# A change to a kernel

A Trainium2 kernel in raw Bass. Each change is traced through the code before it is run; then its result is given, and at the end why.

## The inputs

From the reference program:

~~~python
D_MODEL = 1024
BATCH = 1
SEQ = 128
DEPTH = 1
DEC_BATCH = 1
DEC_SEQ = 1024
PAST_LEN = 128
GRID_W = 64
POS_BASE = 10000.0
EPS = 1e-6
N_MOD = 6
N_DIR = 2
D_MIX = D_MODEL
D_ML = D_MIX // 2
N_ML_HEADS = 4
ML_HEAD = D_ML // N_ML_HEADS
ML_CHUNK = 64
N_GATE = N_DIR * 2 * N_ML_HEADS
D_RG = D_MIX - D_ML
N_RG_BLOCKS = 8
RG_BLOCK = D_RG // N_RG_BLOCKS
RG_C = 8.0
CONV_W = 4
CONV_PAD_LEFT = 2
D_IN = 4 * D_ML + N_GATE + 2 * D_RG
N_EXPERTS = 64
TOP_K = 8
N_GROUPS = 8
TOPK_GROUPS = 4
D_EXPERT = 256
D_SHARED = 256
ROUTED_SCALE = 2.5
MOE_BLOCK = 128
kernel_name = 'hybrid_mlstm_rglru_moe_diffusion_step'
~~~

The reference program's inputs, by name, type and shape:

~~~text
x_prompt: float32 [1, 128, 1024]
x_sample: float32 [1, 1024, 1024]
c: float32 [1, 1024]
state_mlstm_C: float32 [1, 1, 2, 4, 128, 128]
state_mlstm_n: float32 [1, 1, 2, 4, 128]
state_mlstm_m: float32 [1, 1, 2, 4]
state_rglru_h: float32 [1, 1, 2, 512]
c_ctx: float32 [1024]
w_ada: float32 [1, 1024, 6144]
b_ada: float32 [1, 6144]
norm1: float32 [1, 1024]
w_in: float32 [1, 1024, 3088]
mlstm_gate_bias: float32 [1, 2, 2, 4]
mlstm_norm: float32 [1, 512]
rg_conv_w: float32 [1, 4, 512]
rg_conv_b: float32 [1, 512]
rg_wa: float32 [1, 2, 8, 64, 64]
rg_ba: float32 [1, 2, 512]
rg_wx: float32 [1, 2, 8, 64, 64]
rg_bx: float32 [1, 2, 512]
rg_lambda: float32 [1, 2, 512]
rg_norm: float32 [1, 512]
w_out: float32 [1, 1024, 1024]
norm2: float32 [1, 1024]
router_w: float32 [1, 1024, 64]
router_bias: float32 [1, 64]
exp_w1: float32 [1, 64, 1024, 256]
exp_w3: float32 [1, 64, 1024, 256]
exp_w2: float32 [1, 64, 256, 1024]
shared_w1: float32 [1, 1024, 256]
shared_w3: float32 [1, 1024, 256]
shared_w2: float32 [1, 256, 1024]
norm_final: float32 [1024]
~~~

## The kernel

This version passes the check below. Parts that the changes do not touch are left out, as marked.

~~~python
from contextlib import ExitStack
import concourse.bass as bass
from concourse import mybir
F32 = mybir.dt.float32
BF16 = mybir.dt.bfloat16
F32R = mybir.dt.float32r
I32 = mybir.dt.int32
ALU = mybir.AluOpType
ACT = mybir.ActivationFunctionType
AX = mybir.AxisListType.X
P = 128
D = 1024
KT = D // P
NCTX, NLAT = 128, 1024
N = NCTX + NLAT
NT = N // P
SPANS = [(0, NCTX), (NCTX, 512), (NCTX + 512, 512)]
SEGS = [(0, NCTX), (NCTX, NLAT)]
H = 4
DML = H * P
DRG = D - DML
RT = DRG // P
QC, KC, VC, OC, GC = 0, DML, 2 * DML, 3 * DML, 4 * DML
XC, RC = GC + 16, GC + 16 + DRG
EPS = 1e-6
BIG = 1e30
NE, NGRP, DE = 64, 8, 256
# ... lines 28 to 32 left out
WSLOT = 3
NW = 3
# ... lines 35 to 40 stand in the diff
C_ONE = C_SEL + H * P
C_TOK = C_ONE + P
# ... lines 43 to 47 left out
def shape_constants():
# ... lines 49 to 71 left out
    slots = c[:, C_TAB:C_END].view(np.int32).reshape(P, NCOL, 2)
# ... lines 73 to 85 stand in the diff
    loads = [
# ... lines 87 to 106 left out
class Ring:
    def __init__(self, eng, banks, done, free):
        self.eng, self.banks, self.done, self.free, self.n = eng, banks, done, free, 0
    def fill(self):
        if self.n >= len(self.banks):
            self.eng.wait_ge(self.free, self.n - len(self.banks) + 1)
        return self.banks[self.n % len(self.banks)]
    def filled(self, ins):
        ins.then_inc(self.done, 1)
        self.n += 1
    def drain(self):
        self.eng.wait_ge(self.done, self.n + 1)
        return self.banks[self.n % len(self.banks)]
# ... lines 120 to 133 stand in the diff
    with ExitStack() as ctx:
        sb = lambda name, shape, dt=F32: ctx.enter_context(nc.sbuf_tensor(name, shape, dt))
        sem = lambda name: ctx.enter_context(nc.semaphore(name))
# ... lines 137 to 151 left out
        ss, rs = sb("ss1", [P, NT]), sb("rs1", [P, NT])
# ... lines 153 to 158 left out
        GS = N // 3
# ... lines 160 to 166 stand in the diff
        small = small_loads(a, m)
        m.ld_all = 16 * (len(small) - 1)
        TAKE = [[0, 1], [2, 3], [4, 5], [6, 7, 8]]
        group = {t: g for g, tiles in enumerate(TAKE) for t in tiles}
# ... lines 171 to 184 left out
        def _(sp):
            for j in range(NG):
                if j >= NA:
                    sp.wait_ge(full, jobs_before["mod", j - NA] + 1)
# ... lines 189 to 203 left out
        def _(pool):
# ... lines 205 to 220 left out
        def _(pe):
# ... lines 222 to 279 left out
        def _(act):
# ... lines 281 to 296 left out
            def modulate(k):
                for s, (t0, nt) in enumerate(SEGS):
                    ins = act.activation(m.hnT[:, k, t0:t0 + nt], m.hnT[:, k, t0:t0 + nt], ACT.Identity,
                                         scale=sc_col[:, k, s:s + 1], bias=sh_col[:, k, s:s + 1])
                ins.then_inc(done_act, 1)
            for kind, t in seq:
                if kind == "mod":
# ... lines 304 to 306 left out
                    ring.drained(act.activation(mrow[t][:, 256:512], bank[32:34, 0:256], ACT.Copy))
                else:
                    if t == TAKE[group[t]][0]:
                        squares(group[t])
                    for half in range(2):
                        bank = ring.drain()
                        ring.drained(act.activation(m.hnT[:, 4 * half:4 * half + 4, t * P:(t + 1) * P],
                                                    bank[:, :].rearrange("p (k n) -> p k n", k=4), ACT.Copy))
            act.wait_ge(free, total)
# ... lines 316 to 320 left out
            for j in range(3):
                act.activation(g16[:, j * GS:(j + 1) * GS], gate_bank[32 * j:32 * j + 16, 0:GS], ACT.Identity,
# ... lines 323 to 329 stand in the diff
            dve.tensor_tensor(m.ccs[:, :, :].rearrange("p k s -> p s k"), m.cc[:, :, :], cct[:, :, :], ALU.mult).then_inc(silu_c, 1)
            dve.wait_ge(s_cst, 16)
            dve.tensor_copy(pick_row.rearrange("r (c q) -> r c q", q=64),
                            m.ident[0:16, 0:16].unsqueeze(2).to_broadcast([16, 16, 64])).then_inc(pick_set, 1)
            def position(t):
                dve.wait_ge(s_x[group[t]], 16 * len(TAKE[group[t]]))
                if t == 0:
                    dve.sem_inc(x_pos, 1)
# ... lines 338 to 342 left out
                dve.tensor_tensor(x[t][:, 512:1024], x[t][:, 512:1024], posc, ALU.add).then_inc(x_pos, 1)
            def norm(t):
                if t >= 2:
                    dve.wait_ge(full, jobs_before["turn", t - 2] + 2)
                dve.tensor_scalar(hn[t % 2][:, :], x[t][:, :], rs[:, t:t + 1], None, ALU.mult).then_inc(x_hn, 1)
# ... lines 348 to 376 left out
def stage_rglru(nc, a, o, m):
    with ExitStack() as ctx:
        sb = lambda name, shape, dt=F32: ctx.enter_context(nc.sbuf_tensor(name, shape, dt))
        sem = lambda name: ctx.enter_context(nc.semaphore(name))
# ... lines 381 to 383 left out
        aa, (tr, ti), hb = m.rms, m.gt, m.hb
# ... lines 385 to 402 left out
        s_bada, s_mods = sem("ld_bada2"), [sem(f"st_mods2_{j}") for j in range(2)]
# ... lines 404 to 410 stand in the diff
        lam_a, lam_d = sem("lam_exp"), sem("lam_ready")
# ... lines 412 to 420 left out
        def _(sp):
            sp.dma_start(m.table, a["consts"][:, C_TAB:C_END].bitcast(I32).rearrange("p (c w) -> p c w", w=2)).then_inc(m.s_table, 16)
# ... lines 423 to 428 left out
            sp.wait_ge(dir_done, 2 * RT)
# ... lines 430 to 434 left out
        def _(pool):
# ... lines 436 to 462 left out
        def _(pe):
# ... lines 464 to 515 left out
            for i in range(RT):
# ... lines 517 to 530 left out
                if i == ROWS_AT:
                    pe.wait_ge(row_a, 6)
                    pe.wait_ge(row_d, 6)
                    for j0 in range(0, 2 * NT, 4):
                        bank = ring.fill()
                        for j in range(j0, min(j0 + 4, 2 * NT)):
                            mm = pe.transpose(bank[:, (j - j0) * P:(j - j0 + 1) * P], rows[:, j // NT, (j % NT) * P:(j % NT + 1) * P], m.ident)
                        ring.filled(mm)
                    bank = ring.fill()
                    ring.filled(pe.matmul(bank[:, 0:H * 2 * NT], m.ones[0:H, :], decd[:, :, :, :].rearrange("p h d c -> p (h d c)"),
                                          start=True, stop=True))
            gr(RT - 1)
            squares(RT - 1)
# ... lines 544 to 550 stand in the diff
            def xr(i):
# ... lines 552 to 555 left out
                for t0, nt in SPANS:
# ... lines 557 to 559 left out
                    ring.drained(act.activation(xrp[:, at:at + nt], bank[:, 0:nt], ACT.Copy))
            def exp_rows(q):
                if q < 3:
                    src = mx[:, :, :] if q == 2 else rows[32 * (q + 1):32 * (q + 1) + H, :, :]
                    act.activation(rows[32 * (q + 1):32 * (q + 1) + H, :, :], src, ACT.Exp, scale=-1.0 if q == 2 else 1.0).then_inc(row_a, 1)
                if q == 2:
                    act.activation(dec[:, :, :], dec[:, :, :], ACT.Exp).then_inc(row_a, 1)
            def gr(i, beside=None):
                for j, (t0, nt) in enumerate(SPANS):
# ... lines 569 to 571 left out
                    ring.drained(act.activation(m.yT[:, i, t0:t0 + nt], bank[:, 0:nt], ACT.Copy))
# ... lines 573 to 589 left out
            for i in range(RT):
# ... lines 591 to 617 left out
                if i == ROWS_AT:
                    for j0 in range(0, 2 * NT, 4):
                        nj = min(4, 2 * NT - j0)
                        bank = ring.drain()
                        ring.drained(act.activation(m.cols[:, j0:j0 + nj, :, :].rearrange("p j q h -> p (j q) h"),
                                                    bank[:, 0:nj * P].rearrange("p (q x) -> p q x", x=32)[:, :, 0:H], ACT.Copy))
                    bank = ring.drain()
                    ring.drained(act.activation(m.decb[:, :, :, :].rearrange("p h d c -> p (h d c)"), bank[:, 0:H * 2 * NT], ACT.Copy))
            gr(RT - 1)
            squares(RT - 1)
            act.wait_ge(sq_used, RT)
            for j, (t0, nt) in enumerate(SPANS):
# ... lines 630 to 636 stand in the diff
            link(dve.tensor_scalar(lp[:, :], lz[:, :], 2.0, None, ALU.add))
# ... lines 638 to 651 left out
            def conv_tile(i):
                dve.wait_ge(free, NJ_TILE * i + 3 - (6 if i else 0) + (extra(i)))
                for s, (t0, nt) in enumerate(SEGS):
                    for j in range(4):
# ... lines 656 to 659 left out
                        else:
                            ins = dve.scalar_tensor_tensor(xc[:, t0:t0 + nt], src, wj, xc[:, t0:t0 + nt], ALU.mult, ALU.add)
# ... lines 662 to 670 left out
            def rg_dir(i, d):
# ... lines 672 to 689 left out
                if d:
                    link(ins)
                    ins = dve.tensor_tensor(y, y, hb[:, :], ALU.add)
# ... lines 693 to 738 left out
def stage_mlstm(nc, a, o, m):
    with ExitStack() as ctx:
        sb = lambda name, shape, dt=F32: ctx.enter_context(nc.sbuf_tensor(name, shape, dt))
        sem = lambda name: ctx.enter_context(nc.semaphore(name))
        wg, hbuf = m.wg, m.hbuf
        qT, kT = sb("qT", [P, H, N]), sb("kT", [P, H, N])
        v = sb("v", [P, NT, H, P + 1])
# ... lines 746 to 765 stand in the diff
        for j in range(1, NT):
            order += [(0, j), (1, NT - j)]
        met, units = set(), []
        for d, c in order:
# ... lines 770 to 782 stand in the diff
        @block.sync
        def _(sp):
            for g, c0 in enumerate(groups):
# ... lines 786 to 789 left out
                sp.dma_start(buf(g)[:, :, :], w_in[:, :, c0:c0 + 256]).then_inc(s_w[(RG_GROUPS + g) % NW], 16)
                if g == 3:
                    for d in range(2):
                        sp.dma_start(S[:, 1, d, :, 0:P], a["state_mlstm_C"][0, 0, d].rearrange("h d e -> d h e")).then_inc(s_state, 16)
                        sp.dma_start(S[:, 1, d, :, P:P + 1], a["state_mlstm_n"][0, 0, d].rearrange("h (d o) -> d h o", o=1),
                                     allow_slow_non_contiguous=True).then_inc(s_state, 16)
            sp.wait_ge(unit_done, 2)
            for d in range(2):
# ... lines 798 to 804 stand in the diff
                    sp.dma_start(wg[j][:, :, :].rearrange("p k n -> p (k n)")[:, i * D:(i + 1) * D],
                                 m.mods[i:i + 1, part * D:(part + 1) * D].to_broadcast([P, D])).then_inc(m.s_in, 16)
            sp.wait_ge(s_out, 64)
        @block.gpsimd
# ... lines 809 to 814 stand in the diff
            def used():
                pe.wait_ge(full, ring.n)
                pe.sem_inc(w_used, 1)
            for mt in range(2 * H):
                g = mt // 2
                if mt % 2 == 0:
                    landed(pe, g)
                for t0, nt in SPANS:
# ... lines 823 to 826 left out
                    ring.filled(mm)
                if mt % 2:
                    used()
            def token_major(g, t):
                bank = ring.fill()
                for j in range(2):
                    for k in range(KT):
# ... lines 834 to 854 stand in the diff
                    if n >= 0:
# ... lines 856 to 861 left out
                    bank = ring.fill()
# ... lines 863 to 865 left out
                if 0 <= n < U:
# ... lines 867 to 875 left out
                    pe.wait_ge(keys, n + 1)
# ... lines 877 to 887 stand in the diff
            ring = Ring(act, m.ring, full, free)
            def square(i):
                if i >= 2:
                    act.wait_ge(gelu_out, i - 1)
                act.activation(m.gt[i % 2], m.yT[:, i, :], ACT.Square).then_inc(gelu_sq, 1)
            def tanh(i):
                act.wait_ge(gelu_in, i + 1)
                act.activation(m.gt[i % 2], m.gt[i % 2], ACT.Tanh, scale=0.7978845608028654).then_inc(gelu_a, 1)
# ... lines 896 to 898 left out
            for mt in range(2 * H):
                dst, scale = ((qT, 1.0), (kT, float(P) ** -0.5))[mt // H]
                for t0, nt in SPANS:
                    bank = ring.drain()
                    ring.drained(act.activation(dst[:, mt % H, t0:t0 + nt], bank[:, 0:nt], ACT.Copy, scale=scale))
# ... lines 904 to 908 left out
                    square(3)
# ... lines 910 to 922 stand in the diff
                    act.wait_ge(logw, n + 2)
# ... lines 924 to 927 left out
                    for h in range(H):
                        ins = act.activation(kw[:, h, :], bank[:, h * P:(h + 1) * P], ACT.Copy, scale=m.cols[:, j, 1, h:h + 1])
# ... lines 930 to 955 stand in the diff
                dve.wait_ge(gelu_sq, i + 1)
# ... lines 957 to 960 left out
            for i in range(0, RT, 2):
                cubic(i)
                cubic(i + 1)
                for j in (i, i + 1):
                    y, u, t = m.yT[:, H + j, :], m.yT[:, j, :], m.gt[j % 2]
                    dve.wait_ge(gelu_a, j + 1)
# ... lines 967 to 973 stand in the diff
                    dve.wait_ge(logw_in, n + 2)
                    if n >= 1:
                        dve.wait_ge(products, n)
                    for h in range(H):
                        ins = dve.scalar_tensor_tensor(eb[(n + 1) % 2][:, h, :], PM[:, h * P:(h + 1) * P],
# ... lines 979 to 983 left out
                if 0 <= n < U:
# ... lines 985 to 990 left out
                    for h in range(H):
                        ins = dve.tensor_tensor(nd[:, h, :], nd[:, h, :], px(h), ALU.add)
                    link(ins)
                    for h in range(H):
                        st = S[:, seq, d, h, :]
                        ins = dve.scalar_tensor_tensor(st, st, m.decb[:, h, d, c:c + 1], px(8 + h), ALU.mult, ALU.add)
                    ins.then_inc(unit_done, 1)
                    dve.wait_ge(unit_done, n + 1)
                if 0 <= n < U:
                    dn = nd[:, :, P]
                    link(dve.scalar_tensor_tensor(d1[:, :], dn, -1.0, dn, ALU.mult, ALU.max))
                    link(dve.tensor_tensor(d1[:, :], d1[:, :], m.cols[:, j, 3, :], ALU.max))
                    link(dve.reciprocal(d1[:, :], d1[:, :]))
                    rd = d1[:, :].unsqueeze(2).to_broadcast([P, H, P])
                    if second:
                        link(dve.tensor_tensor(nd[:, :, 0:P], nd[:, :, 0:P], rd, ALU.mult))
                        link(dve.tensor_tensor(hbuf[:, c, :, :], hbuf[:, c, :, :], nd[:, :, 0:P], ALU.add))
# ... lines 1008 to 1025 stand in the diff
        size = n if dt != BF16 else n // 2
        for j, room in enumerate(left):
# ... lines 1028 to 1032 left out
    r.sc, r.sbias, r.work, r.chosen, r.place, r.rbias = (take(NE) for _ in range(6))
# ... lines 1034 to 1036 left out
    r.maskb, r.before = ([take(NE, BF16) for _ in range(2)] for _ in range(2))
# ... lines 1038 to 1040 left out
    r.blk, r.first, r.wsum = take(4), take(1), take(1)
# ... lines 1042 to 1049 left out
        ins = dve.max(r.top[:, g, :], r.sbias[:, g * 8:(g + 1) * 8])
# ... lines 1051 to 1089 left out
def stage_route(nc, a, m):
    with ExitStack() as ctx:
        sb = lambda name, shape, dt=F32: ctx.enter_context(nc.sbuf_tensor(name, shape, dt))
        sem = lambda name: ctx.enter_context(nc.semaphore(name))
        wo, gate, scale, shift = m.wo, m.gate, m.scale, m.shift
# ... lines 1095 to 1097 left out
        sq = sb("sq4", [P, D])
# ... lines 1099 to 1109 stand in the diff
        mixed, x2_new, x2_sq, hn_new, picked = (sem(n) for n in ("mixed", "x2_new", "x2_sq", "hn2_new", "picked"))
        block = ctx.enter_context(nc.Block())
        @block.sync
        def _(sp):
# ... lines 1114 to 1125 left out
            sp.dma_start(n2row[:, :], a["norm2"].to_broadcast([P, D])).then_inc(s_in, 16)
            sp.dma_start(rw[:, :, :], a["router_w"][0].rearrange("(k p) n -> p k n", p=P)).then_inc(s_in, 16)
            sp.dma_start(r.rbias, a["router_bias"].to_broadcast([P, NE])).then_inc(s_in, 16)
# ... lines 1129 to 1142 left out
        def _(pool):
# ... lines 1144 to 1156 left out
        def _(pe):
# ... lines 1158 to 1193 left out
        def _(act):
            ring = Ring(act, m.ring, full, free)
            def place_out(t):
# ... lines 1197 to 1199 left out
                ring.drained(act.activation(r.rank[t % 2], bank[:, 0:NE], ACT.Copy))
            for t in range(NT):
# ... lines 1202 to 1204 left out
                act.activation(sq[:, :], x[t % 2][:, :], ACT.Square, accum_out=ss[:, t:t + 1]).then_inc(x2_sq, 1)
                for half in range(2):
                    bank = ring.drain()
                    ring.drained(act.activation(hT[t % 2][:, 4 * half:4 * half + 4, :],
# ... lines 1209 to 1212 left out
                ring.drained(act.activation(r.ex[t % 2], bank[:, 0:NE], ACT.Exp, scale=-1.0))
                if t >= 1:
# ... lines 1215 to 1221 stand in the diff
            link(dve.memset(r.gs[:, NGRP:16], -BIG))
            link(dve.memset(r.t8, -BIG))
            dve.wait_ge(s_in, m.n_route)
            for s in range(2):
                link(dve.scalar_tensor_tensor(scale[s], scale[s], 1.0, n2row[:, :], ALU.add, ALU.mult))
            def residual(t):
# ... lines 1228 to 1230 left out
                if t >= 2:
                    dve.wait_ge(s_hn[t % 2], 16 * (t // 2))
                    dve.wait_ge(full, jobs(t - 2) + 2)
                h = hn[t % 2]
                for half in range(2):
                    c = slice(half * 512, (half + 1) * 512)
                    ins = dve.tensor_tensor(h[:, c], m.banks[2 + 2 * (t % 2) + half][:, :], gate[s][:, c], ALU.mult)
                link(ins)
                dve.tensor_tensor(x[t % 2][:, :], x[t % 2][:, :], h[:, :], ALU.add).then_inc(x2_new, 1)
            def norm(t):
                s, h = min(t, 1), hn[t % 2]
# ... lines 1242 to 1248 stand in the diff
            def jobs(t):
                return 3 * t + max(t - 1, 0)
            def pick(t):
                dve.wait_ge(free, jobs(t) + 3)
                choose(link, dve, r, t)
                if t >= 1:
                    dve.wait_ge(full, jobs(t) + 4)
                link(dve.tensor_tensor(r.before[(t + 1) % 2], r.before[t % 2], r.mask[t % 2], ALU.add))
                dve.tensor_copy(r.maskb[t % 2], r.mask[t % 2]).then_inc(picked, 1)
            def slots(t):
                dve.wait_ge(free, jobs(t + 1) + 4)
# ... lines 1260 to 1274 left out
def stage_experts(nc, a, m):
    with ExitStack() as ctx:
        sb = lambda name, shape, dt=F32: ctx.enter_context(nc.sbuf_tensor(name, shape, dt))
        sem = lambda name: ctx.enter_context(nc.semaphore(name))
# ... lines 1279 to 1283 left out
        idx_g, idx_s = [sb(f"idx_g{j}", [P, 1], I32) for j in range(2)], sb("idx_s", [P, 1], I32)
        hs, hb = [sb(f"hs{j}", [P, DE]) for j in range(2)], [sb(f"hb{j}", [P, DE]) for j in range(2)]
        hT = sb("hT5", [P, 2, P])
        y = [sb(f"y{j}", [P, D]) for j in range(2)]
# ... lines 1288 to 1294 stand in the diff
        w_ready, listed, turned, xt_ready, up_done, act_done, h_done = (sem(n) for n in (
# ... lines 1296 to 1305 left out
        def entry(eng, i, hi, lo=0):
# ... lines 1307 to 1318 left out
        def _(sp):
# ... lines 1320 to 1399 left out
        def _(pool):
# ... lines 1401 to 1470 left out
        def _(pe):
# ... lines 1472 to 1545 left out
        def _(act):
# ... lines 1547 to 1576 left out
            def blocks_out():
                act.wait_ge(tail_pe, 3)
                act.activation(m.tab[:, 0:4 * P], b_tail[0:1, 0:4 * P], ACT.Copy).then_inc(tail_act, 1)
                act.wait_ge(tail_act, TAB)
# ... lines 1581 to 1597 left out
            with act.Fori(0, n) as r:
                for u in range(2):
# ... lines 1600 to 1603 left out
                    xt(r * 2 + (u + NSH + 2), j)
# ... lines 1605 to 1611 stand in the diff
                    dve.wait_ge(ht_out, b)
# ... lines 1613 to 1616 left out
                dve.scalar_tensor_tensor(hb[j][:, :], hs[j][:, :], weight, b_up[j][:, DE:2 * DE], ALU.mult, ALU.mult).then_inc(h_done, 1)
# ... lines 1618 to 1626 left out
            def x_low(b, j):
# ... lines 1628 to 1630 left out
                for i in range(2):
                    ins = dve.tensor_tensor(xT[j][1][:, 4 * i:4 * i + 4, :], b_turn[i][:, :].rearrange("p (k n) -> p k n", k=4),
# ... lines 1633 to 1694 left out
def stage_final(nc, a, o, m):
    with ExitStack() as ctx:
        sb = lambda name, shape, dt=F32: ctx.enter_context(nc.sbuf_tensor(name, shape, dt))
        sem = lambda name: ctx.enter_context(nc.semaphore(name))
        BATCH = 3
        x = [m.late[:, t, :] for t in range(NT)]
        gate, nfrow = [m.late[:, NT + s, :] for s in range(2)], m.late[:, NT + 2, :]
# ... lines 1702 to 1708 stand in the diff
            for t in range(NT):
                sp.dma_start(y[t][:, :], m.yacc[t * P:(t + 1) * P, :]).then_inc(s_y[t], 16)
        @block.gpsimd
        def _(pool):
            for t in range(NT):
                pool.wait_ge(y_new, t + 1)
# ... lines 1715 to 1718 left out
        def _(act):
            for t in range(NT):
                act.wait_ge(x_new, t + 1)
                if t >= 1:
                    act.wait_ge(x_sq, t)
                act.activation(sq[:, :], x[t], ACT.Square, accum_out=ss[:, t:t + 1]).then_inc(x_sq, 1)
                if t % BATCH == BATCH - 1:
                    c = slice(t + 1 - BATCH, t + 1)
                    act.wait_ge(x_sq, t + 1)
# ... lines 1728 to 1734 stand in the diff
                dve.tensor_tensor(x[t], x[t], y[t][:, :], ALU.add).then_inc(x_new, 1)
            def root(t0):
                c = slice(t0, t0 + BATCH)
                dve.wait_ge(rooted, t0 // BATCH + 1)
                link(dve.reciprocal(rs[:, c], rs[:, c]))
# ... lines 1740 to 1742 left out
            for t0 in range(0, NT, BATCH):
# ... lines 1744 to 1746 left out
                for t in range(t0, t0 + BATCH):
                    dve.scalar_tensor_tensor(x[t], x[t], rs[:, t:t + 1], nfrow, ALU.mult, ALU.mult).then_inc(y_new, 1)
# ... lines 1749 to 1755 left out
def program(nc, a, o):
    m = Bag()
    with ExitStack() as ctx:
        sb = lambda name, shape, dt=F32: ctx.enter_context(nc.sbuf_tensor(name, shape, dt))
        sem = lambda name: ctx.enter_context(nc.semaphore(name))
# ... lines 1761 to 1763 left out
        m.banks = [ctx.enter_context(nc.psum_tensor(f"bank{j}", [P, 512], F32)) for j in range(8)]
        m.ring = m.banks[0:2]
        m.cst = sb("cst", [P, C_TAB])
        m.ident, m.tri, m.iota = m.cst[:, C_ID:C_ID + P], m.cst[:, C_TRI:C_TRI + P], m.cst[:, C_IOTA:C_IOTA + P]
        m.neg = [m.cst[:, C_NEGF:C_NEGF + P], m.cst[:, C_NEGB:C_NEGB + P]]
        m.sel = m.cst[0:H, C_SEL:C_SEL + H * P].rearrange("p (h t) -> p h t", h=H)
# ... lines 1770 to 1775 stand in the diff
        m.spare = shared
        m.mn = shared[0:H, :].rearrange("p (d n) -> p d n", d=2)
        m.slots = shared[:, 0:2 * NCOL].bitcast(I32).rearrange("p (c w) -> p c w", w=2)
        m.table = nc.dram_tensor("slot_table", (P, NCOL, 2), I32, kind="Internal").ap()
        m.s_table = sem("st_table")
        m.tab = sb("tab", [1, 4 * P + NE + 4], I32)
        big = sb("big", [P, KT * N + RT * 4 * P + KT * 256])
        m.hnT = big[:, 0:KT * N].rearrange("p (k n) -> p k n", k=KT)
# ... lines 1784 to 1789 left out
        m.rt = route_tiles(big[:, KT * N:KT * N + RT * 4 * P], shared[:, 2 * NCOL:2 * N])
        with ExitStack() as mixer:
# ... lines 1792 to 1800 left out
            with ExitStack() as proj:
# ... lines 1802 to 1805 left out
                with ExitStack() as mid:
                    m.hbuf = mid.enter_context(nc.sbuf_tensor("hbuf", [P, NT, H, P], F32))
# ... lines 1808 to 1825 left out
    data.update(consts=consts, pos_row=pos_row, pos_col=pos_col)
# ... lines 1827 to 1834 left out
~~~

## The check

Each version is built for the chip and then run in the instruction-level simulator with its race detector on. The run must end, and the outputs must be finite and agree with the reference within bounds. A version can fail by a data race, a semaphore race, a deadlock, NaN or inf, wrong values, a read of memory that it has not written, or a refusal by the build. The simulator fills memory that was never written with NaN and refuses most reads of bytes that still belong to an earlier tile.

## Change 1, to the kernel above

~~~diff
--- before.py
+++ after.py
@@ -35,6 +35,7 @@
 RG_GROUPS = 4
 FIRST_MODS, ALL_MODS = 4, 12
 NA_BUFS = 2
+NFIN = 4
 RS_MAGIC = 1597463007.0
 C_ID, C_TRI, C_IOTA, C_NEGF, C_NEGB = 0, P, 2 * P, 3 * P, 4 * P
 C_SEL = 5 * P
@@ -73,13 +74,16 @@
     slots[:, :, 0] = N + np.arange(P, dtype=np.int32)[:, None]
     c[:, C_TAB:C_END] = slots.reshape(P, 2 * NCOL).view(np.float32)
     return c, row, col
+class Steps:
+    def __init__(self, sem):
+        self.sem, self.n = sem, 0
 class Chain:
-    def __init__(self, eng, sem):
-        self.eng, self.sem, self.n = eng, sem, 0
+    def __init__(self, eng, steps):
+        self.eng, self.steps = eng, steps
     def __call__(self, ins):
-        self.n += 1
-        ins.then_inc(self.sem, 1)
-        self.eng.wait_ge(self.sem, self.n)
+        self.steps.n += 1
+        ins.then_inc(self.steps.sem, 1)
+        self.eng.wait_ge(self.steps.sem, self.steps.n)
 def feat(ap):
     return ap.rearrange("(i p) -> p i", p=P)
 def small_loads(a, m):
@@ -120,14 +124,23 @@
     def drained(self, ins):
         ins.then_inc(self.free, 1)
         self.n += 1
-def newton_rsqrt(link, dve, x, y, t, i32, steps=4):
-    link(dve.tensor_scalar(i32, x.bitcast(I32), 1, None, ALU.logical_shift_right))
-    link(dve.tensor_scalar(y.bitcast(I32), i32, -1.0, RS_MAGIC, ALU.mult, ALU.add))
-    link(dve.tensor_scalar(x, x, -0.5, None, ALU.mult))
+def newton_rsqrt(link, eng, x, y, t, steps=4):
+    link(eng.tensor_scalar(y.bitcast(I32), x.bitcast(I32), -0.5, RS_MAGIC, ALU.mult, ALU.add))
+    link(eng.tensor_scalar(x, x, -0.5, None, ALU.mult))
     for _ in range(steps):
-        link(dve.tensor_tensor(t, y, y, ALU.mult))
-        link(dve.tensor_tensor(t, t, x, ALU.mult))
-        link(dve.scalar_tensor_tensor(y, t, 1.5, y, ALU.add, ALU.mult))
+        link(eng.tensor_tensor(t, y, y, ALU.mult))
+        link(eng.tensor_tensor(t, t, x, ALU.mult))
+        link(eng.scalar_tensor_tensor(y, t, 1.5, y, ALU.add, ALU.mult))
+def newton_rsqrt_pool(link, pool, x, y, t, steps):
+    link(pool.tensor_copy(t, x.bitcast(I32)))
+    link(pool.tensor_scalar(t, t, -0.5, RS_MAGIC, ALU.mult, ALU.add))
+    link(pool.tensor_copy(y.bitcast(I32), t))
+    link(pool.tensor_scalar(x, x, -0.5, None, ALU.mult))
+    for _ in range(steps):
+        link(pool.tensor_tensor(t, y, y, ALU.mult))
+        link(pool.tensor_tensor(t, t, x, ALU.mult))
+        link(pool.tensor_scalar(t, t, 1.5, None, ALU.add))
+        link(pool.tensor_tensor(y, y, t, ALU.mult))
 class Bag:
     pass
 def stage_norm1(nc, a, m):
@@ -160,7 +173,7 @@
         e_cc, silu_c = sem("exp_cc"), sem("silu_c")
         full, free = sem("full1"), sem("free1")
         mod_row, cols_in, cols_ready, gates_out = (sem(n) for n in ("mod_row", "mod_columns_in", "mod_columns_ready", "gates_copied"))
-        dch, x_pos, x_sq, x_root, x_hn = (sem(n) for n in ("dve_chain1", "x_pos", "x_sq", "x_root", "x_hn"))
+        x_pos, x_sq, x_root, x_hn = (sem(n) for n in ("x_pos", "x_sq", "x_root", "x_hn"))
         done_act, done_dve = sem("modulated_act"), sem("modulated_dve")
         w_ada = a["w_ada"][0].rearrange("(p k) n -> p k n", k=KT)
         w_in = a["w_in"][0].rearrange("(k p) n -> p k n", p=P)
@@ -323,7 +336,7 @@
                                bias=m.gbias[32 * j:32 * j + 16, 0:1]).then_inc(gates_out, 1)
         @block.vector
         def _(dve):
-            link = Chain(dve, dch)
+            link = Chain(dve, m.dve_steps)
             dve.wait_ge(e_cc, 1)
             link(dve.tensor_scalar(cct[:, :, :], cct[:, :, :], 1.0, None, ALU.add))
             link(dve.reciprocal(cct[:, :, :], cct[:, :, :]))
@@ -404,7 +417,6 @@
         ada_used, mod_summed, mod_out = (sem(n) for n in ("ada_used", "mod_summed", "mod_copied"))
         w_ada = a["w_ada"][0].rearrange("(p k) n -> p k n", k=KT)
         full, free = sem("full2"), sem("free2")
-        dch, ach, pch = sem("dve_chain2"), sem("act_chain2"), sem("pool_chain2")
         s_win, s_rgw, s_out = m.s_win, m.s_rgw, sem("st_rg")
         zeroed, win_used = sem("zeroed"), sem("win_used2")
         row_d, row_a = sem("rows_dve"), sem("rows_act")
@@ -544,7 +556,7 @@
         @block.scalar
         def _(act):
             ring = Ring(act, m.ring, full, free)
-            link = Chain(act, ach)
+            link = Chain(act, m.act_steps)
             rowj = [0]
             act.wait_ge(lam_d, 1)
             act.activation(lz[:, :], lq[:, :], ACT.Exp, scale=-1.0).then_inc(lam_a, 1)
@@ -630,7 +642,7 @@
                 act.activation(aa[:, t0:t0 + nt], SUMB[j][:, 0:nt], ACT.Identity, scale=1.0 / DRG, bias=m.epsc)
         @block.vector
         def _(dve):
-            link = Chain(dve, dch)
+            link = Chain(dve, m.dve_steps)
             link(dve.tensor_scalar(hb_g[:, :, :, :], m.bgate[:, :, :, :], 0.5, None, ALU.mult))
             dve.scalar_tensor_tensor(lq[:, :], m.lam[:, :], -1.0, m.lam[:, :], ALU.mult, ALU.max).then_inc(lam_d, 1)
             dve.wait_ge(lam_a, 1)
@@ -746,20 +758,20 @@
         S = sb("S", [P, 2, 2, H, P + 1])
         eb = [sb(f"eb{j}", [P, H, P]) for j in range(2)]
         work = m.bd[:, :, :, :, :].rearrange("p i d k n -> p (i d k n)")
-        kw, ob = (work[:, j * DML:(j + 1) * DML].rearrange("p (h e) -> p h e", h=H) for j in range(2))
+        kw = work[:, 0:DML].rearrange("p (h e) -> p h e", h=H)
         sqs = work[:, 2 * DML:2 * DML + P]
         nd = work[:, 2 * DML + P:2 * DML + P + H * (P + 1)].rearrange("p (h e) -> p h e", h=H)
-        d1, ss, rs, rt = (sb(f"ml_{n}", [P, H]) for n in ("den", "ss", "rs", "rt"))
-        ri = sb("ml_ri", [P, H], I32)
+        d1, rt = (sb(f"ml_{n}", [P, H]) for n in ("den", "rt"))
+        ss, rs = (sb(f"ml_{n}", [P, NFIN, H]) for n in ("ss", "rs"))
         PS, PM, PX = m.banks[2], m.banks[3], m.banks[4:8]
         full, free = sem("full3"), sem("free3")
-        dch = sem("dve_chain3")
         s_w = m.s_win
         root, gelu_sq, gelu_in, gelu_a, gelu_out = (sem(n) for n in ("rms_root", "gelu_squared", "gelu_in", "gelu_tanh", "gelu_out"))
         w_used, s_state, s_out, pset = sem("win_used3"), sem("ld_state"), sem("st_state"), sem("ones_set")
         logw_in, logw, weights, probs, keys, products, unit_done = (sem(n) for n in (
             "scores_ready", "logw_ready", "weights_ready", "probs_ready", "keys_ready", "products_ready", "unit_done"))
         h_new, fin_sq, y_ready = sem("h_new"), sem("fin_squares"), sem("y_ready")
+        rs_ready = sem("root_of_head_ready")
         w_in = a["w_in"][0].rearrange("(k p) n -> p k n", p=P)
         groups = [QC, QC + 256, KC, KC + 256, VC, VC + 256, OC, OC + 256]
         order = [(0, 0), (1, 0)]
@@ -770,13 +782,20 @@
             units.append((d, c, c in met))
             met.add(c)
         U = len(units)
+        seconds = [n for n in range(U) if units[n][2]]
+        place = {n: s for s, n in enumerate(seconds)}
+        o_tiles = [units[n][1] for n in seconds]
+        HALF_TILES = [(o_tiles[s], j) for s, j in [(0, 0), (1, 0), (0, 1), (1, 1)] + [(s, j) for s in range(2, NT) for j in range(2)]]
+        needs_halves = [max(i for i, (c, _) in enumerate(HALF_TILES) if c == o_tiles[s]) + 1 for s in range(NT)]
+        def out_gate(c):
+            return m.yT[:, 0:H, c * P:(c + 1) * P]
         first = 3 * 2 * H + NT
         def buf(g):
             return wg[(RG_GROUPS + g) % NW]
         def landed(eng, g):
             eng.wait_ge(s_w[(RG_GROUPS + g) % NW], 16 * ((RG_GROUPS + g) // NW + 1))
-        def jobs(n):
-            return first + n + 1 + sum(u[2] for u in units[:n + 1]) + sum(u[2] for u in units[:max(n - 1, 0)])
+        def half_job(i):
+            return first + i + 1 + min(i, U) + sum(k + 3 < i - 1 for k in seconds)
         def px(j):
             return PX[j // 3][:, (j % 3) * (P + 1):(j % 3 + 1) * (P + 1)]
         block = ctx.enter_context(nc.Block())
@@ -798,7 +817,7 @@
                 sp.dma_start(o[2][0, 0, d].rearrange("h d e -> d h e"), S[:, 0, d, :, 0:P]).then_inc(s_out, 16)
                 sp.dma_start(o[3][0, 0, d].rearrange("h (d o) -> d h o", o=1), S[:, 0, d, :, P:P + 1],
                              allow_slow_non_contiguous=True).then_inc(s_out, 16)
-            sp.wait_ge(full, jobs(U - 1))
+            sp.wait_ge(full, half_job(len(HALF_TILES) - 1))
             sp.dma_start(m.hnT[:, :, 0:D], a["w_out"][0].rearrange("(k p) n -> p k n", p=P)).then_inc(m.s_wo, 16)
             for j, part in enumerate((2, 3, 4)):
                 for i in range(2):
@@ -809,6 +828,16 @@
         def _(pool):
             pool.memset(v[:, :, :, P:P + 1], 1.0).then_inc(pset, 1)
             pool.memset(S[:, 0, :, :, :], 0.0).then_inc(pset, 1)
+            link = Chain(pool, m.pool_steps)
+            for k in range(NT):
+                pool.wait_ge(fin_sq, H * (k + 1))
+                if k >= NFIN:
+                    pool.wait_ge(y_ready, k - NFIN + 1)
+                v_, r_ = ss[:, k % NFIN, :], rs[:, k % NFIN, :]
+                link(pool.tensor_scalar(v_, v_, 1.0 / P, EPS, ALU.mult, ALU.add))
+                newton_rsqrt_pool(link, pool, v_, r_, rt[:, :], 3)
+                pool.tensor_scalar(r_, r_, 0.5, None, ALU.mult).then_inc(rs_ready, 1)
+                pool.wait_ge(rs_ready, k + 1)
         @block.tensor
         def _(pe):
             ring = Ring(pe, m.ring, full, free)
@@ -834,21 +863,28 @@
                         mm = pe.matmul(bank[:, j * 256:(j + 1) * 256], m.hnT[:, k, t * P:(t + 1) * P],
                                        buf(g + j)[:, k, :], start=(k == 0), stop=(k == KT - 1))
                 ring.filled(mm)
+            def half_gate(i):
+                c, j = HALF_TILES[i]
+                if i in (0, 2):
+                    landed(pe, 6 + j)
+                bank = ring.fill()
+                for k in range(KT):
+                    mm = pe.matmul(bank[:, 0:256], m.hnT[:, k, c * P:(c + 1) * P], buf(6 + j)[:, k, :],
+                                   start=(k == 0), stop=(k == KT - 1))
+                ring.filled(mm)
             landed(pe, 4)
             landed(pe, 5)
             for t in range(NT):
                 token_major(4, t)
             used()
             used()
-            pe.wait_ge(free, ring.n)
-            pe.wait_ge(pset, 2)
-            pe.wait_ge(s_state, 64)
-            for n in range(-1, U + 1):
-                if 0 <= n < U and units[n][2]:
-                    if n == [j for j in range(U) if units[j][2]][0]:
-                        landed(pe, 6)
-                        landed(pe, 7)
-                    token_major(6, units[n][1])
+            for n in range(-1, U + 3):
+                if n + 1 < len(HALF_TILES):
+                    half_gate(n + 1)
+                if n == -1:
+                    pe.wait_ge(free, first)
+                    pe.wait_ge(pset, 2)
+                    pe.wait_ge(s_state, 64)
                 if n + 1 < U:
                     d, c, _ = units[n + 1]
                     ch = slice(c * P, (c + 1) * P)
@@ -877,11 +913,11 @@
                     for h in range(H):
                         mm = pe.matmul(px(8 + h), kw[:, h, :], v[:, c, h, :], start=True, stop=True)
                     mm.then_inc(products, 1)
-                if n >= 1 and units[n - 1][2]:
+                if n - 3 in place:
                     bank = ring.fill()
-                    pe.wait_ge(y_ready, sum(u[2] for u in units[:n]))
+                    pe.wait_ge(y_ready, place[n - 3] + 1)
                     for h in range(H):
-                        mm = pe.transpose(bank[:, h * P:(h + 1) * P], hbuf[:, units[n - 1][1], h, :], m.ident)
+                        mm = pe.transpose(bank[:, h * P:(h + 1) * P], hbuf[:, units[n - 3][1], h, :], m.ident)
                     ring.filled(mm)
         @block.scalar
         def _(act):
@@ -910,13 +946,22 @@
             for t in range(NT):
                 bank = ring.drain()
                 ring.drained(act.activation(v[:, t, :, 0:P], bank[:, :].rearrange("p (h e) -> p h e", h=H), ACT.Copy))
-            for n in range(-1, U + 1):
-                fins = sum(u[2] for u in units[:max(n, 0)])
-                if 0 <= n < U and units[n][2]:
+            act.wait_ge(gelu_out, RT)
+            for n in range(-1, U + 3):
+                if n + 1 < len(HALF_TILES):
+                    c, i = HALF_TILES[n + 1]
                     bank = ring.drain()
-                    if fins >= 1:
-                        act.wait_ge(y_ready, fins)
-                    ring.drained(act.activation(ob[:, :, :], bank[:, :].rearrange("p (h e) -> p h e", h=H), ACT.Tanh, scale=0.5))
+                    ring.drained(act.activation(out_gate(c)[:, 2 * i:2 * i + 2, :], bank[:, 0:256].rearrange("p (h e) -> p h e", e=P),
+                                                ACT.Tanh, scale=0.5))
+                if n - 1 in place:
+                    c, k = units[n - 1][1], place[n - 1]
+                    act.wait_ge(h_new, n)
+                    if k >= NFIN:
+                        act.wait_ge(rs_ready, k - NFIN + 1)
+                    for h in range(H):
+                        if k or h:
+                            act.wait_ge(fin_sq, H * k + h)
+                        act.activation(sqs[:, :], hbuf[:, c, h, :], ACT.Square, accum_out=ss[:, k % NFIN, h:h + 1]).then_inc(fin_sq, 1)
                 if n + 1 < U:
                     d, c, _ = units[n + 1]
                     j = d * NT + c
@@ -930,26 +975,16 @@
                     ring.drained(ins)
                     act.wait_ge(free, ring.n)
                     act.sem_inc(keys, 1)
-                if n >= 1 and units[n - 1][2]:
-                    c = units[n - 1][1]
+                if n - 3 in place:
+                    c = units[n - 3][1]
                     bank = ring.drain()
                     for h in range(H):
                         ins = act.activation(m.yT[:, h, c * P:(c + 1) * P], bank[:, h * P:(h + 1) * P], ACT.Copy,
                                              scale=m.mlnc[:, h:h + 1])
                     ring.drained(ins)
-                if 0 <= n < U and units[n][2]:
-                    c = units[n][1]
-                    act.wait_ge(h_new, n + 1)
-                    if fins >= 1:
-                        act.wait_ge(y_ready, fins)
-                    for h in range(H):
-                        ins = act.activation(sqs[:, :], hbuf[:, c, h, :], ACT.Square, accum_out=ss[:, h:h + 1])
-                        ins.then_inc(fin_sq, 1)
-                        act.wait_ge(fin_sq, H * fins + h + 1)
         @block.vector
         def _(dve):
-            link = Chain(dve, dch)
-            fins = 0
+            link = Chain(dve, m.dve_steps)
             def cubic(i):
                 y, u, t = m.yT[:, H + i, :], m.yT[:, i, :], m.gt[i % 2]
                 link(dve.scalar_tensor_tensor(y, y, m.rgnc[:, i:i + 1], m.rms, ALU.mult, ALU.mult))
@@ -967,7 +1002,7 @@
                     link(dve.scalar_tensor_tensor(t, t, 1.0, u, ALU.add, ALU.mult))
                     dve.scalar_tensor_tensor(y, t, 0.5, y, ALU.mult, ALU.mult).then_inc(gelu_out, 1)
             dve.wait_ge(gelu_out, RT)
-            for n in range(-1, U + 1):
+            for n in range(-1, U + 2):
                 if n + 1 < U:
                     d, c, _ = units[n + 1]
                     j = d * NT + c
@@ -1008,18 +1043,13 @@
                     else:
                         link(dve.tensor_tensor(hbuf[:, c, :, :], nd[:, :, 0:P], rd, ALU.mult))
                     dve.sem_inc(h_new, 1)
-                if 0 <= n < U and units[n][2]:
-                    c = units[n][1]
-                    fins += 1
-                    dve.wait_ge(fin_sq, H * fins)
-                    link(dve.tensor_scalar(ss[:, :], ss[:, :], 1.0 / P, EPS, ALU.mult, ALU.add))
-                    newton_rsqrt(link, dve, ss[:, :], rs[:, :], rt[:, :], ri[:, :])
-                    link(dve.tensor_scalar(rs[:, :], rs[:, :], 0.5, None, ALU.mult))
+                if n - 2 in place:
+                    k, c = place[n - 2], units[n - 2][1]
                     hb = hbuf[:, c, :, :]
-                    dve.wait_ge(free, jobs(n))
-                    link(dve.scalar_tensor_tensor(hb, ob[:, :, :], 1.0, hb, ALU.add, ALU.mult))
-                    dve.tensor_tensor(hb, hb, rs[:, :].unsqueeze(2).to_broadcast([P, H, P]), ALU.mult).then_inc(y_ready, 1)
-                    dve.wait_ge(y_ready, fins)
+                    dve.wait_ge(free, half_job(needs_halves[k] - 1))
+                    dve.wait_ge(rs_ready, k + 1)
+                    link(dve.scalar_tensor_tensor(hb, out_gate(c), 1.0, hb, ALU.add, ALU.mult))
+                    dve.tensor_tensor(hb, hb, rs[:, k % NFIN, :].unsqueeze(2).to_broadcast([P, H, P]), ALU.mult).then_inc(y_ready, 1)
 def route_tiles(first, second):
     r, left = Bag(), [first, second]
     def take(n, dt=F32):
@@ -1099,11 +1129,9 @@
         hT = [sb(f"hT4_{j}", [P, KT, P]) for j in range(2)]
         rw = sb("rw", [P, KT, NE])
         ss, rs, rt = sb("ss4", [P, NT]), sb("rs4", [P, 1]), sb("rt4", [P, 1])
-        ri = sb("ri4", [P, 1], I32)
         zero = sb("zero", [P, D])
         r, s_entry, slotted = m.rt, m.s_entry, m.slotted
         full, free = sem("full4"), sem("free4")
-        dch = sem("dve_chain4")
         s_wo, s_in, s_x = m.s_wo, m.s_in, [sem(f"ld_x2_{j}") for j in range(2)]
         s_x2, s_hn = [sem(f"st_x2_{j}") for j in range(2)], [sem(f"st_hn2_{j}") for j in range(2)]
         s_zero, zero_set = sem("st_zero"), sem("zero_set")
@@ -1215,7 +1243,7 @@
                     place_out(t - 1)
         @block.vector
         def _(dve):
-            link = Chain(dve, dch)
+            link = Chain(dve, m.dve_steps)
             link(dve.tensor_copy(r.trib, m.tri))
             link(dve.tensor_copy(r.onesb, m.ones))
             link(dve.memset(r.before[0], 0.0))
@@ -1242,7 +1270,7 @@
                 dve.wait_ge(x2_sq, t + 1)
                 v = ss[:, t:t + 1]
                 link(dve.tensor_scalar(v, v, 1.0 / D, EPS, ALU.mult, ALU.add))
-                newton_rsqrt(link, dve, v, rs[:, :], rt[:, :], ri[:, :], steps=3)
+                newton_rsqrt(link, dve, v, rs[:, :], rt[:, :], steps=3)
                 link(dve.scalar_tensor_tensor(h[:, :], x[t % 2][:, :], rs[:, :], scale[s], ALU.mult, ALU.mult))
                 dve.tensor_tensor(h[:, :], h[:, :], shift[s], ALU.add).then_inc(hn_new, 1)
                 dve.wait_ge(hn_new, t + 1)
@@ -1288,7 +1316,7 @@
         b_turn, b_up, b_h, b_down = m.banks[1:3], m.banks[3:5], m.banks[5], m.banks[6:8]
         s_w, s_w2 = m.s_w, [sem(f"ld_w2_{j}") for j in range(WSLOT)]
         s_entry, slotted, s_slots = m.s_entry, m.slotted, sem("ld_slots")
-        tail_pe, tail_act, tail_dve, dch = (sem(n) for n in ("places_summed", "places_copied", "tile_chosen", "dve_chain5"))
+        tail_pe, tail_act, tail_dve = (sem(n) for n in ("places_summed", "places_copied", "tile_chosen"))
         TAB = 3
         b_tail = m.banks[0]
         w2_ready = sem("down_weights_in")
@@ -1605,7 +1633,7 @@
                     y_half(b, j)
         @block.vector
         def _(dve):
-            link = Chain(dve, dch)
+            link = Chain(dve, m.dve_steps)
             def hidden(b, j, q=None):
                 dve.wait_ge(act_done, b + 1)
                 if not (isinstance(b, int) and b < 2):
@@ -1702,7 +1730,7 @@
         y, sq = [sb(f"y6_{t}", [P, D]) for t in range(NT)], sb("sq6", [P, D])
         ss, rs = sb("ss6", [P, NT]), sb("rs6", [P, NT])
         s_y, s_out = [sem(f"ld_y6_{t}") for t in range(NT)], sem("st_y")
-        dch, x_new, x_sq, y_new, rooted = (sem(n) for n in ("dve_chain6", "x3_new", "x3_sq", "y_new", "rooted"))
+        x_new, x_sq, y_new, rooted = (sem(n) for n in ("x3_new", "x3_sq", "y_new", "rooted"))
         block = ctx.enter_context(nc.Block())
         @block.sync
         def _(sp):
@@ -1728,7 +1756,7 @@
                     act.activation(rs[:, c], ss[:, c], ACT.Sqrt, scale=1.0 / D, bias=m.epsc).then_inc(rooted, 1)
         @block.vector
         def _(dve):
-            link = Chain(dve, dch)
+            link = Chain(dve, m.dve_steps)
             def add(t):
                 dve.wait_ge(s_y[t], 16)
                 link(dve.tensor_tensor(y[t][:, :], y[t][:, :], gate[min(t, 1)], ALU.mult))
@@ -1770,6 +1798,7 @@
         m.ones = m.cst[:, C_ONE:C_ONE + P]
         m.epsc = m.cst[:, C_EPS:C_EPS + 1]
         m.ld = sem("ld_small")
+        m.dve_steps, m.act_steps, m.pool_steps = Steps(sem("dve_steps")), Steps(sem("act_steps")), Steps(sem("pool_steps"))
         m.s_gates, m.s_rgw, m.s_win = sem("ld_gates"), sem("ld_rgw"), [sem(f"ld_win_{j}") for j in range(NW)]
         m.s_wo, m.s_in = sem("ld_wo"), sem("ld_route")
         shared = sb("shared", [P, 2 * N])
~~~

### Trace

1. Hunks in order.
- `NFIN = 4` is new. `Steps` holds a semaphore and a count; `Chain` now counts in a shared `Steps`.
- `newton_rsqrt` loses the shift and `i32`. `newton_rsqrt_pool` is new.
- norm1, rglru, mlstm, route, experts and final take `m.dve_steps` or `m.act_steps`; their own chain semaphores, `pch` included, go.
- mlstm: `ob` and `ri` go, and `ss`, `rs` become `[P, 4, 4]`. The output gate moves into `m.yT[:, 0:H]`, made by half-tile jobs. `half_job` replaces `jobs` on `sp` and `dve`. Pool computes the root, signalled by `rs_ready`. Squares run at n-1, the final multiply at n-2, the transpose at n-3.
- route drops `ri4`; `program` makes the three `Steps`.

2. Shared chain. Does a later stage's count match its semaphore? `self.steps.n += 1` pairs with one `then_inc`, each engine has its own object, and each link waits at once. For straight code the values agree across stages. A link inside the `Fori` of experts would raise the semaphore past the Python count and let the links of `stage_final` pass early. The printed `hidden` ends in `.then_inc(h_done, 1)` with no link. Its other lines and the loop body are left out, so this is not settled.

3. `pch` is removed while the pool body of rglru is left out and has no changed line. If it used `pch` the build would stop on the name. No printed line uses it. The same holds for any unprinted `newton_rsqrt` call in the old form; both printed calls are updated. These remain small risks.

4. Root arithmetic. On DVE, the int32 bits of `x` are read as fp32, multiplied by -0.5, added to 1597463007 and written as int32. For x near 1 the bits are about 1.065e9, giving about 1.065e9, inside int32. Rounding past 2^24 costs tens of units in the bits, harmless as a seed. A 3.4% seed error falls to about 1.7e-3, 5e-6, then rounding, so three steps suffice. The Pool form casts to float in `t`, forms the seed, casts back into `y`, then adds 1.5 and multiplies separately: the same formula with x already times -0.5. All operands are SBUF, so Pool's lack of PSUM access is not met. Each Pool step is linked, which covers the warning about the eight cores.

5. Units. U = 18. Order: (0,0),(1,0),(0,1),(1,8),(0,2),(1,7),(0,3),(1,6),(0,4),(1,5),(0,5),(1,4),(0,6),(1,3),(0,7),(1,2),(0,8),(1,1). `seconds` = 1, 10 to 17, nine of them. `o_tiles` = 0,5,4,6,3,7,2,8,1. `HALF_TILES` has 18 entries: (0,0),(5,0),(0,1),(5,1),(4,0),(4,1), and so on. `needs_halves` = 3, 4, 6, 8, ..., 18.

6. Ring order. PE per n: half (n+1 < 18), key job (n+1 < 18), head transpose (n-3 in place). ACT drains half, key, transpose in the same order under the same conditions. `first` = 24+9 = 33. Half 0 is job 34: `half_job(0)` = 34. Half 2 at n=1: jobs before it are 2 halves and 2 keys, so 38; formula 33+3+2 = 38. Half 17 at n=16: 18 halves, 17 keys, transposes at n=4,13,14,15, so 33+18+17+4 = 72; the sum over k+3 < 16 takes k = 1,10,11,12, also 4. The counts agree.

7. Start. Half 0 is filled before `pe.wait_ge(free, first)`. `fill` waits free ≥ 32, so its bank is drained. The wait for 33 still stands before q, k and v are read, and ACT can give 33 without half 0. `landed` runs at halves 0 and 2 for groups 6 and 7. Their slots are 1 and 2; group 7 takes the slot of group 4, and both `used()` calls precede the loop. Weights are in place.

8. Gate buffer. Does the tanh overwrite gelu input `u = m.yT[:, j, :]`? `act.wait_ge(gelu_out, RT)` lets all four reads finish first. Does that wait cycle? The DVE gelu needs ACT's squares and tanhs; `square(3)` is issued before the wait, the `tanh(3)` call lies in unprinted lines. The tanh view [P,2,128] matches 256 bank columns. ACT later overwrites the same tile with the transposed head only after `full` of a transpose that waited `y_ready`, behind the DVE read of `out_gate(c)`.

9. Final of unit 1 (k=0). DVE signals `h_new` = 2 at n=1. ACT at n=2 waits h_new ≥ 2, squares four heads with `fin_sq` 1 to 4, each waiting for the previous because they share `sqs`. Pool waits 4, works in slot 0, sets `rs_ready` 1. DVE at n=3 waits free ≥ 38 (half 2, drained in ACT's n=1) and rs_ready 1. PE at n=4 waits y_ready 1. ACT drains at n=4. No engine waits on a later iteration of another.

10. Slot reuse, k=4 (unit 13). ACT at n=14 waits rs_ready ≥ 1 before rewriting `ss` slot 0: Pool's last use of it was finished. Pool waits y_ready ≥ 1 before rewriting `rs` slot 0, whose reader gave that value. At k=8, both wait for 5, the count of slot 0's previous user k=4. `rt` belongs to Pool alone here. Pool waiting for y_ready k-3 needs DVE at place k-4, long past.

11. `hbuf`. ACT's square reads come before DVE's in-place multiply through fin_sq, Pool, then `dve.wait_ge(rs_ready, k + 1)`. The first DVE instruction is linked before the second reads. No later unit touches that c. DVE no longer waits on its own `y_ready`, yet its following instructions use `nd`, `eb`, `S` and other tiles of `hbuf`, so nothing is read back.

12. Tail. ACT squares unit 17 at n=18 (h_new ≥ 18), DVE finishes at n=19 (its loop reaches 19) with half_job(17) = 72, and PE and ACT end at n=20. `n + 1 < U` and `0 <= n < U` guard the rest. Waits removed with the old tail concerned only second units; units 2 to 9 ran without them, so `kw` and bank reuse must rest on other waits, some in unprinted lines.

13. `sp` waits full ≥ 72 before loading `w_out` into `hnT` and the rows into `wg`. Half 17 is the last reader of both, and per the Trainium skill's TensorE page matmuls complete in order. That load is covered. Head transposes after job 72 read `hbuf`, not `hnT`.

14. PSUM. Each half writes only columns 0:256 of a ring bank with its own start, and ACT reads only those. The two engines meet a bank only across `full`/`free`, as the skill's PSUM page demands. SBUF change is small: `ss` and `rs` grow by 48 bytes each, and `ri`, `ri4` go.

15. Weighing. No printed line gives a fault. The riskiest new access is DVE's read of `out_gate(c)` with `rs` in the final multiply, closed by `dve.wait_ge(free, half_job(needs_halves[k] - 1))` and `dve.wait_ge(rs_ready, k + 1)`. What remains is unseen: a link in a dynamic loop, or a leftover `pch`. The forecast is a pass.

Verdict before the run: it passes the check (chance of passing: 80 in 100).

### Result

The version passed the check. It also gave the right result on a Trainium2 chip.

## Why change 1 passed

A near version failed with a data race:

~~~text
RaceCondition: Single-core race (core 0)
WRITE(hbuf) without proper synchronization with prior op READ(hbuf) which is Activation instruction #383, but this WRITE is only synchronized with Activation instructions through #378.
Prior Instruction I-3876 : ACT Activation wait:S[fin_squares]>=28 out=[dt.float32@big_set+10240:[[13312, 128], [1, 128]], dt.float32@ml_ss_set+12:[[16, 128], [1, 1]]] in=[dt.float32@hbuf_set+4096:[[4608, 128], [1, 128]], 0, 1, 0] func=ActivationFunctionType.Square  update:S[fin_squares]++1
[cut]
~~~

From that version to this one (the hunks that bear on the fault; 18 others are left out):

~~~diff
--- before.py
+++ after.py
@@ -1045,6 +1048,6 @@
                     hb = hbuf[:, c, :, :]
                     dve.wait_ge(free, half_job(needs_halves[k] - 1))
+                    dve.wait_ge(rs_ready, k + 1)
                     link(dve.scalar_tensor_tensor(hb, out_gate(c), 1.0, hb, ALU.add, ALU.mult))
-                    dve.wait_ge(rs_ready, k + 1)
                     dve.tensor_tensor(hb, hb, rs[:, k % NFIN, :].unsqueeze(2).to_broadcast([P, H, P]), ALU.mult).then_inc(y_ready, 1)
 def route_tiles(first, second):
~~~

The risk is DVE's in-place write of `hbuf` while ACT still squares the same tile. ACT's `Square` reads `hbuf[:, c, h, :]` and adds to `fin_sq`. Pool waits for `H * (k + 1)` of them before it raises `rs_ready`. DVE runs `dve.wait_ge(rs_ready, k + 1)` before the first multiply into `hb`, so all four reads are complete.

In the near version that wait stood after the first multiply. Its message names the ACT Square waiting `S[fin_squares]>=28`, which is H * 7 + 0: k = 7, head 0, with `hbuf` offset 4096 = tile 8, unit 16. The write was ordered only through Activation #378, not #383. The one wait directly before it, `half_job(needs_halves[k] - 1)`, is for half 15, which ACT drains at n = 14, whereas these squares run at n = 17.

For middle units, ACT's `keys` increment for unit n follows the squares of unit n-2, so DVE's work on unit n likely ordered them (its product wait is not printed). At DVE's n = 18 no such unit is left.

The rule is in the message: a write must be synchronised with the prior read on another engine. The skill's overview likewise calls unsynchronised access a real hazard. The near version on a chip: not run.

The trace in hindsight. Step 11 decided it: it follows the squares through `fin_sq` and Pool to `rs_ready`, before the in-place multiply, which is the order the near version lacked. It did not note that the tail is where only this wait helps.

The recount agrees: 18 units, nine seconds, job 38 for half 2 and job 72 for half 17.

Steps 2, 3, 8 and 12 left doubts on unprinted lines: a link in a dynamic loop, a leftover `pch`, the `tanh(3)` call, and reuse of `kw` and the banks. The simulator pass and the right result on the chip show none of them spoils this run.

To carry over. When an in-place write moves to a later pipeline step than the reads on another engine, check that a wait covering those reads stands before the first write, and test the last iterations, where waits belonging to further units no longer occur.
